# A change to a kernel

A Trainium2 kernel in raw Bass. Each change is traced through the code before it is run; then its result is given, and at the end why.

## The inputs

From the reference program:

~~~python
D_MODEL = 2048
BATCH = 1
SEQ = 1024
DEPTH = 2
CHUNK = 64
WINDOW = 128
WINDOW_CHUNKS = WINDOW // CHUNK
HEAD_DIM = 64
N_Q_HEADS = 16
N_KV_HEADS = 2
Q_PER_KV = N_Q_HEADS // N_KV_HEADS
D_ATTN = N_Q_HEADS * HEAD_DIM
D_KV = N_KV_HEADS * HEAD_DIM
D_RNN = 1024
N_RNN_BLOCKS = 16
RNN_BLOCK = D_RNN // N_RNN_BLOCKS
D_MIX = D_ATTN + D_RNN
D_IN = D_ATTN + 2 * D_KV + D_ATTN + D_RNN + D_RNN
CONV_WIDTH = 4
LRU_C = 8.0
ROPE_THETA = 10000.0
EPS = 1e-6
NEG_INF = -1e30
kernel_name = "hymba_swa_sink_rglru_hybrid"
_drawn_inputs = setup_inputs
def setup_inputs(seed: int = 0) -> dict:
    key = jax.random.key(seed)
    ks = jax.random.split(key, 16)
    f32 = jnp.float32
    x = jax.random.normal(ks[0], (BATCH, SEQ, D_MODEL), f32)
    norm_gain = 1.0 + 0.01 * jax.random.normal(ks[1], (DEPTH, D_MODEL), f32)
    w_in = jax.random.normal(ks[2], (DEPTH, D_MODEL, D_IN), f32) * D_MODEL ** -0.5
    conv_w = jax.random.normal(ks[3], (DEPTH, CONV_WIDTH, D_RNN), f32) * CONV_WIDTH ** -0.5
    conv_b = 0.01 * jax.random.normal(ks[4], (DEPTH, D_RNN), f32)
    w_rgate = jax.random.normal(ks[5], (DEPTH, N_RNN_BLOCKS, RNN_BLOCK, RNN_BLOCK), f32) * RNN_BLOCK ** -0.5
    b_rgate = 0.01 * jax.random.normal(ks[6], (DEPTH, D_RNN), f32)
    w_igate = jax.random.normal(ks[7], (DEPTH, N_RNN_BLOCKS, RNN_BLOCK, RNN_BLOCK), f32) * RNN_BLOCK ** -0.5
    b_igate = 0.01 * jax.random.normal(ks[8], (DEPTH, D_RNN), f32)
    a_c = jax.random.uniform(ks[9], (DEPTH, D_RNN), f32, minval=0.9, maxval=0.999)
    a0 = a_c ** (1.0 / LRU_C)
    lru_param = jnp.log(a0) - jnp.log1p(-a0)
    sinks = jax.random.normal(ks[10], (DEPTH, N_Q_HEADS), f32)
    w_out = jax.random.normal(ks[11], (DEPTH, D_MIX, D_MODEL), f32) * D_MIX ** -0.5
    final_gain = 1.0 + 0.01 * jax.random.normal(ks[12], (D_MODEL,), f32)
    return {"x": x, "norm_gain": norm_gain, "w_in": w_in, "conv_w": conv_w, "conv_b": conv_b,
            "w_rgate": w_rgate, "b_rgate": b_rgate, "w_igate": w_igate, "b_igate": b_igate,
            "lru_param": lru_param, "sinks": sinks, "w_out": w_out, "final_gain": final_gain}
def setup_inputs(seed=0):
    import zlib
    import numpy as np
    out = dict(_drawn_inputs(seed))
    spreads = {}
    factors = {'norm_gain': 8.0,
     'b_rgate': 8.0,
     'b_igate': 8.0,
     'sinks': 8.0,
     'final_gain': 33.621,
     'conv_b': 3.488}
    for name, (base, spread) in spreads.items():
        noise = np.random.default_rng([zlib.crc32(name.encode()), seed]).standard_normal(out[name].shape)
        drawn = base * np.exp(spread * noise) if base else spread * noise
        out[name] = __import__('jax').numpy.asarray(drawn.astype(out[name].dtype))
    for name, factor in factors.items():
        out[name] = (out[name] * factor).astype(out[name].dtype)
    return out
~~~

## The kernel

This version passes the check below. Parts that the changes do not touch are left out, as marked.

~~~python
from contextlib import ExitStack
import numpy as np
import concourse.bass as bass
from concourse import mybir
F32 = mybir.dt.float32
F32R = mybir.dt.float32r
ALU = mybir.AluOpType
ACT = mybir.ActivationFunctionType
AX_X = mybir.AxisListType.X
P = 128
DEPTH = 2
D = 2048
SEQ = 1024
TOK = 512
HALVES = SEQ // TOK
HD = 64
CH = 64
NCH = TOK // CH
KT = D // P
AT = 8
RT = 8
NKV = 2
TPK = AT // NKV
CW = 4
GW = 256
KU = 2
UPG = KT // KU
# ... lines 28 to 35 stand in the diff
STORES_A = ((0, 4), (4, 8), (8, 12), (12, 16))
# ... lines 37 to 39 left out
LAST = HALVES - 1
# ... lines 41 to 51 left out
STREAM = [(g, j) for j in range(5) for g in range(2)] + [(g, j) for g in range(2) for j in range(5, UPG)]
# ... lines 53 to 62 stand in the diff
LEAD = ((0, 0, 0, None), (1, 0, 1, 1), (3, 1, 1, 0), (2, 1, 0, 2))
LATE_OF = ((4, 0, 0, None), (5, 0, 1, None), (6, 1, 0, 3))
A11, S2, S3, S1, A12, S4, A22, A21 = range(8)
WHOLE = {A11: 0, A12: 1, A21: 2, A22: 3}
# ... lines 67 to 84 stand in the diff
    new = [("plain", *STREAM[s])] if s < 2 * UPG else beats_of(h, l, s // UPG)[s % UPG]
    BEAT[at] = list(range(len(UNIT), len(UNIT) + len(new)))
# ... lines 87 to 101 stand in the diff
def after(test):
    return 1 + max(n for n, unit in enumerate(UNIT) if test(*unit))
# ... lines 104 to 107 left out
LED = [(h, l, g) for h in range(HALVES) for l in range(DEPTH) for g in SEVEN[h, l]]
LED_AT = [[after(lambda *u: u == (h, l, "lead", g, b)) for h, l, g in LED] for b in range(4)]
# ... lines 110 to 118 stand in the diff
    return STREAM.index((GROUPS.index((what, t // 2)), UPG - 1)) + 1
SS = (12, 2)
# ... lines 121 to 127 stand in the diff
VAL = [v + 14 for v in VISIT[:NP]]
SB = 32
# ... lines 130 to 149 stand in the diff
XS = O0 + (OG - 1) * UPG + 1
GATES = [(what, 2 * g + m) for what, g in GROUPS if what in ("ga", "gr") for m in range(2)]
G0 = [slot_of(*gate) + 2 * (gate[1] % 2) for gate in GATES]
G1 = [max(G0[n] + 2, R0[t] + 14 if what == "gr" else VISIT[NP // 2 * (t // TPK + 1) + 1] + 4 + t % 2)
      for n, (what, t) in enumerate(GATES)]
# ... lines 155 to 157 left out
def build(nc, xt, w, blocks, gates, par, fgain, cossin, ident, out):
    with ExitStack() as ctx:
        def sb(name, shape, dt=F32):
            return ctx.enter_context(nc.sbuf_tensor(name, [P, *shape], dt))
        def over(name, at, shape, dt=F32R):
            return nc.alloc_sbuf_tensor_at(name, [P, *shape], dt, offset=at)
        def sem(name):
            return ctx.enter_context(nc.semaphore(name))
        operand = sb("operand", [KT, 2, TOK], F32R)
        x = sb("x", [KT, TOK])
        x_end = nc.sbuf_base
        mixed = sb("mixed", [KT, TOK])
# ... lines 170 to 177 stand in the diff
        tab = sb("tab", [2, TOK])
        xcut = sb("xcut", [2, TOK], F32R)
# ... lines 180 to 184 left out
        xr = sb("xr", [CW - 1 + TOK])
# ... lines 186 to 213 left out
        xsum = {zone: [over(f"xsum_{zone}{i}", t_at[zone][i], [2, 4, HT]) for i in range(NPAIR)] for zone in t_at}
        xraw = {zone: [over(f"xraw_{zone}{i}", t_at[zone][i] + (1 - HI_PART[zone][i]) * t_size // 2, [4, HT], F32)
# ... lines 216 to 221 stand in the diff
                q[:, 0, :, :, :].rearrange("p b t c -> p (b t c)")[:, 0:KB * HD].rearrange("p (n d) -> p n d", n=KB)]
        scaled_a = mixed[:, 0:KT // 2, :].rearrange("p k t -> p (k t)").rearrange("p (k t) -> p k t", k=KT)
        proj = [ctx.enter_context(nc.psum_tensor(f"proj{i}", [P, TOK], F32)) for i in range(4)]
# ... lines 225 to 231 left out
        w_in = [sem(f"w_in{i}") for i in range(RING)]
        gain_in = sem("gain_in")
        pars_in = sem("pars_in")
# ... lines 235 to 244 stand in the diff
        ss_done = sem("ss_done")
# ... lines 246 to 250 left out
        w_hi = sem("w_hi")
# ... lines 252 to 273 left out
        w_lo = sem("w_lo")
# ... lines 275 to 321 left out
        block = ctx.enter_context(nc.Block())
# ... lines 323 to 333 left out
        def at_t(h, l, zone, n):
            return NPAIR * ZONES.index((h, l, zone)) + n + 1
        def source(n):
# ... lines 337 to 342 stand in the diff
            return sums[SUMS[what], l, g].rearrange("r (q c) -> (r q) c", c=TOK)
        def batch_of(l, g):
            return next(n for n, (bl, first, size) in enumerate(BATCH) if bl == l and g - first in range(size))
        def bank_of(l, tile):
            return proj[2 * ((l * (PG + OG) + tile // 2) % 2) + tile % 2]
        def per_layer(h, l, count, n):
            return h * (DEPTH * count) + (l * count + n)
        def gate_buf(n):
            return mixed[:, KT - 2 + n, :] if n < 2 else gy[:, n % 2, :]
        def last_bank(half, m):
            return proj[2 * ((DEPTH * (PG + OG) - 1 + half) % 2) + m]
# ... lines 354 to 360 left out
        def _(sp_):
            def x_load(h, i):
                if i == 0:
                    for k in range(2):
# ... lines 365 to 407 stand in the diff
                                sp_.dma_start(out[h - 1, :, a:b, :], x[:, a:b, :]).then_inc(stored[a // 4], 16)
                        if s + 8 in R0:
                            j = R0.index(s + 8)
                            n = l * RT + j
                            sp_.wait_ge(gw_lo, h * (DEPTH * RT) + (n + 1))
                            sp_.dma_start(gw[:, n % GRING, :, :], gates[l, j]).then_inc(gw_in[n % GRING], 16)
                        if l == 1 and s == O0 + 12 and h == LAST:
                            sp_.wait_ge(v_done, per_layer(h, l, NP, NP))
                            sp_.dma_start(idn, ident).then_inc(idn_in, 16)
                        if l == 1 and s == O0 + 12 and h < LAST:
                            sp_.wait_ge(op_lo, at_op(h, 1, 1, KT - 1))
                            sp_.wait_ge(xsum_done, at_t(h, 1, "out", NPAIR - 1))
                            for i in range(KT // 4):
                                x_load(h + 1, i)
                        if l == 1 and s == O0 + (OG - 1) * UPG + 4 and h < LAST:
# ... lines 423 to 428 stand in the diff
            for a, b in STORES_F:
                sp_.wait_ge(fin_act, (b + 1) // 2)
                sp_.wait_ge(fin_dve, b // 2)
# ... lines 432 to 434 left out
            sp_.wait_ge(out_done_s, 16 * (len(STORES_A) + len(STORES_F)))
            for n in stored:
                sp_.wait_ge(n, 16 * LAST)
        @block.gpsimd
        def _(pool):
# ... lines 440 to 456 left out
            for n in range(len(BATCH) + 1):
# ... lines 458 to 477 left out
                if before:
                    pool.wait_ge(built[S4], 32 * n)
        @block.tensor
        def _(pe):
# ... lines 482 to 484 left out
            pe.sem_inc(s_done, 1)
# ... lines 486 to 493 stand in the diff
                if n == BEAT[h, l, 0][0]:
                    pe.wait_ge(evac, h * (DEPTH * TILES) + (l * TILES + 2))
                if g in SEVEN[h, l] and kind == "late" and j == 0:
# ... lines 497 to 522 stand in the diff
                zone = zone_of(g)
                what, m, half, t = (LEAD if kind == "lead" else LATE_OF)[j]
                if t is not None and g == next(i for i in SEVEN[h, l] if zone_of(i) == zone):
                    pe.wait_ge(xsum_lo, at_t(h, l, zone, NPAIR - 1))
                for i, pair in enumerate(JS[zone]):
                    for p, (a, b) in enumerate(((0, 0), (0, 1), (1, 0))):
# ... lines 529 to 534 left out
                        last = pe.matmul(bank_of(l, 2 * g + m)[:, HT * half:HT * half + HT],
                                         wcut[:, n % RING, a, P * i:P * i + P], src,
                                         start=(kind == "lead" and j % 2 == 0 and (i, p) == (0, 0)),
# ... lines 538 to 546 stand in the diff
                    k = KU * j + kk
# ... lines 548 to 554 stand in the diff
                if half == 0 or i < RING or i == UPG - 1:
                    last.then_inc(unit_done, 1)
# ... lines 557 to 559 left out
            def first_units():
                pe.wait_ge(evac, 4)
                for k in range(KU):
                    for s in range(2):
                        for a, b in ((0, 0), (0, 1), (1, 0)):
# ... lines 565 to 571 left out
                            for m in range(2):
                                c = k * GW + m * P
                                last = pe.matmul(proj[2 * s + m][:, :], wcut[:, s, a, c:c + P], operand[:, k, b, :],
# ... lines 575 to 610 left out
            def values(h, l, p):
                kv = 2 * p // NCH
                pe.wait_ge(pt_done, per_layer(h, l, NP, p + 1))
                if 2 * p % NCH == 0:
                    pe.wait_ge(vkey_dve, per_layer(h, l, 2 * WB, WB * (kv + 1)))
                    pe.wait_ge(vkey_act, per_layer(h, l, 2 * WB, WB * (kv + 1)))
                pe.wait_ge(exp_done, per_layer(h, l, 9 * NP, 9 * min(p + 2, NP)))
                if p > 0:
                    pe.wait_ge(attn_done, per_layer(h, l, 4 * NP, 4 * p))
                else:
                    pe.wait_ge(root_done, 3 * h + l + 1)
                gates_read = sum(r + 7 < VAL[p] for r in R0)
                if gates_read:
                    pe.wait_ge(i_done, per_layer(h, l, 2 * RT, 2 * gates_read))
                for b in range(WB):
                    for t in range(TPK):
                        for i in range(2):
                            rows = slice(SB * t, SB * t + SB)
                            c = (2 * p + i) % NCH
                            last = pe.matmul(ps_v[HD * i:HD * i + HD, t, :, :], vkey[kv][rows, 2 * c + b, :],
                                             probT[rows, :, i, :, SB * b:SB * b + SB], start=b == 0, stop=b == WB - 1)
                last.then_inc(v_done, 1)
# ... lines 633 to 674 left out
            def token_squares(part, src):
                for c in range(HT // P):
                    last = pe.matmul(ps_tok, src[:, HT + P * c:HT + P * c + P], pick[:, 1 - c:3 - c],
                                     start=(part, c) == (0, 0), stop=(part, c) == (2, 1))
                return last
            def fin_transposes(n):
# ... lines 681 to 693 left out
                for k in range(4):
                    t0 = HT + P * c
                    last = pe.transpose(fin_bank(n)[:, P * k:P * k + P], x[:, 4 * g + k, t0:t0 + P], idn[:, :])
# ... lines 697 to 707 left out
        @block.scalar
# ... lines 709 to 721 stand in the diff
                if zone == "out" and i >= 2:
                    act.wait_ge(op_lo, at_op(h, l, 1, AT + RT // 2 * (i - 1) - 1))
                act.activation(xsum[zone][i][:, HI_PART[zone][i], :, :], xraw[zone][i][:, :, :],
                               ACT.Copy).then_inc(xsum_hi, 1)
            def lead_copy_out(h, l, g):
                n = LED.index((h, l, g))
                act.wait_ge(unit_done, LED_AT[1][n])
# ... lines 729 to 823 left out
            def exponent(h, l, p, i):
# ... lines 825 to 830 left out
                for odd in range(2):
                    for pair in range(2):
                        act.activation(prob[:, odd, i, pair, :], ps_s[:, odd, i, pair, :], ACT.Exp, scale=HD ** -0.5,
                                       bias=stat[:, 1, odd, i, pair:pair + 1],
                                       accum_out=stat[:, 3, odd, i, pair:pair + 1]).then_inc(exp_done, 1)
# ... lines 836 to 842 stand in the diff
                        t0 = CH * (c + i)
                        act.activation(mixed[HD * odd:HD * odd + HD, TPK * kv:TPK * kv + TPK, t0:t0 + CH],
                                       ps_v[HD * i:HD * i + HD, :, odd, :], ACT.Copy).then_inc(attn_done, 1)
            def gate_weights_hi(h, l, j):
# ... lines 847 to 849 left out
                act.activation(gwcut[:, :, 0, :], gw[:, n % GRING, :, :], ACT.Copy).then_inc(gw_hi, 1)
# ... lines 851 to 900 left out
            for h in range(HALVES):
# ... lines 902 to 912 stand in the diff
# ... lines 913 to 928 left out
                        if h > 0 and l == 0 and s == SS_OUT - 1:
# ... lines 930 to 936 stand in the diff
                            if l == 0 and s == SQ_AT[k]:
                                square(h, 0, k)
# ... lines 939 to 945 stand in the diff
# ... lines 946 to 980 left out
# ... lines 981 to 987 stand in the diff
# ... lines 988 to 990 left out
                        for g in range(OG - 1):
                            late = LATE if g == OG - 2 and l == DEPTH - 1 and h == LAST else 0
# ... lines 993 to 998 left out
                        for g in SEVEN[h, l]:
# ... lines 1000 to 1008 stand in the diff
                if half == 0:
                    act.wait_ge(acc_done, at_acc(LAST, DEPTH * KT + k - 1))
# ... lines 1011 to 1014 left out
            weight_hi(TOTAL)
# ... lines 1016 to 1022 stand in the diff
# ... lines 1023 to 1030 left out
        def _(dve):
# ... lines 1032 to 1041 left out
            def mark(ins):
                ins.then_inc(step, 1)
# ... lines 1044 to 1051 stand in the diff
                pair = KU * JS[zone][i]
# ... lines 1053 to 1055 left out
                if zone == "in":
                    src = x if l == 1 else mixed
# ... lines 1058 to 1064 stand in the diff
                        for k in (pair, pair + 1):
                            dve.wait_ge(x_sem(k), 16 * (h + 1))
                        if h > 0:
                            dve.wait_ge(stored[T_ROOM[i]], 16 * h)
# ... lines 1069 to 1248 left out
            def conv(h, l, j):
                group_done(h, l, tile_of("xr", j))
                dve.wait_ge(conv_done, per_layer(h, l, RT, j))
                dve.tensor_copy(xr[:, 0:CW - 1], chist[:, l, j, :])
                dve.tensor_tensor(xr[:, CW - 1:], bank_of(l, tile_of("xr", j))[:, :], rstd[:, :], ALU.mult).then_inc(evac, 1)
                dve.wait_ge(evac, at_evac(h, l, tile_of("xr", j)))
                dve.tensor_copy(chist[:, l, j, :], xr[:, TOK:TOK + CW - 1])
# ... lines 1256 to 1283 left out
            def lru_m2(h, l, j):
                dve.wait_ge(a_done, per_layer(h, l, 3 * RT, 3 * j + 3))
# ... lines 1286 to 1292 stand in the diff
                                       ALU.mult, ALU.add).then_inc(scan_done, 1)
# ... lines 1294 to 1301 stand in the diff
                dve.wait_ge(abs_done, 1)
# ... lines 1303 to 1316 left out
                dve.tensor_scalar(sinks, sinks, HD ** 0.5, None, ALU.mult).then_inc(dve_set, 1)
# ... lines 1318 to 1324 stand in the diff
            x_lo(-1, DEPTH, 1)
# ... lines 1326 to 1330 left out
            for h in range(HALVES):
                for l in range(DEPTH):
                    for s in range(SLOTS):
# ... lines 1334 to 1339 left out
                        for g in range(OG - 1):
                            late = LATE if g == OG - 2 and l == DEPTH - 1 and h == LAST else 0
                            if s == O0 + UPG * (g + 1) + late:
# ... lines 1343 to 1353 stand in the diff
                                for n in range(NPAIR):
# ... lines 1355 to 1377 left out
                        if s - 4 in R0:
# ... lines 1379 to 1385 stand in the diff
                            for k in (KT - 2, KT - 1):
# ... lines 1387 to 1398 left out
                                scale_out(h - 1, k)
# ... lines 1400 to 1406 stand in the diff
# ... lines 1407 to 1431 left out
                                gated(h, l, n)
# ... lines 1433 to 1444 stand in the diff
                        for g in range(OG - 1):
                            late = LATE if g == OG - 2 and l == DEPTH - 1 and h == LAST else 0
                            if s == O0 + UPG * (g + 1) + 1 + late:
# ... lines 1448 to 1456 stand in the diff
                dve.tensor_tensor(x[:, t, part], last_bank(half, t % 2)[:, 0:HT], x[:, t, part],
                                  ALU.add).then_inc(fin_res, 1)
            def half_scale(i):
                dve.wait_ge(gained, LAST * KT + 2 * i + 2)
                to = rout[:, 0:HT].unsqueeze(1).to_broadcast([P, 2, HT])
                dve.tensor_tensor(scaled_a[:, 2 * i:2 * i + 2, :], x[:, 2 * i:2 * i + 2, 0:HT], to,
                                  ALU.mult).then_inc(half_out, 2)
# ... lines 1464 to 1473 left out
            dve.wait_ge(half_recip, 1)
# ... lines 1475 to 1484 stand in the diff
                half_scale(i)
# ... lines 1486 to 1516 left out
    xt = arr(x)[0].T.reshape(KT, P, HALVES, TOK).transpose(2, 1, 0, 3)
# ... lines 1518 to 1522 left out
    blocks = pairs.reshape(DEPTH, PG + OG, NPAIR, P, KU, 2, P).transpose(5, 4, 0, 1, 3, 2, 6)
    blocks = blocks.reshape(4, DEPTH, PG + OG, P // 4, 4 * TOK)
# ... lines 1525 to 1535 left out
    arrays = {"xt": xt, "w": w, "blocks": blocks, "gates": gates, "par": par, "fgain": tiles(final_gain),
              "cossin": rope_tables(), "ident": np.eye(P, dtype=np.float32)}
# ... lines 1538 to 1546 left out
    last = y[LAST].reshape(-1)
    first = last[:HT * D].reshape(P, KT, HT).transpose(2, 1, 0).reshape(HT, D)
    return np.ascontiguousarray(np.concatenate([early, first, last[HT * D:].reshape(HT, D)])[None])
~~~

## The check

Each version is built for the chip and then run in the instruction-level simulator with its race detector on. The run must end, and the outputs must be finite and agree with the reference within bounds. A version can fail by a data race, a semaphore race, a deadlock, NaN or inf, wrong values, a read of memory that it has not written, or a refusal by the build. The simulator fills memory that was never written with NaN and refuses most reads of bytes that still belong to an earlier tile.

## Change 1, to the kernel above

~~~diff
--- before.py
+++ after.py
@@ -28,8 +28,9 @@
 PG = 17
 OG = 8
 SLOTS = (PG + OG) * UPG
-RING = 4
-AHEAD = RING - 1
+RING = 6
+AHEAD = 3
+X_FIRST = 4
 HT = TOK // 2
 FIN = [(2 * i + m, c) for i in range(KT // 8) for c in range(HT // P) for m in range(2)]
 NF = len(FIN)
@@ -53,10 +54,9 @@
 STREAM += [(g, j) for g in range(2, PG + OG) for j in range(UPG)]
 X_EARLY = 8
 WARM = 9
-IN_FIRST = {(0, 0): 6, (0, 1): 4, (1, 0): 7, (1, 1): 4}
 IN_LAST = 15
-SEVEN = {(h, l): (*range(IN_FIRST[h, l], IN_LAST + 1),
-                  *range(PG + 2, PG + (7 if (h, l) == (LAST, DEPTH - 1) else 8)))
+IN_SEVEN = {(0, 0): (), (0, 1): (), (1, 0): range(7, IN_LAST + 1), (1, 1): range(7, IN_LAST + 1)}
+SEVEN = {(h, l): (*IN_SEVEN[h, l], *range(PG + 2, PG + (7 if (h, l) == (LAST, DEPTH - 1) else 8)))
          for h in range(HALVES) for l in range(DEPTH)}
 NPAIR = 4
 JS = {"in": (0, 1, 4, 5), "out": (0, 1, 2, 3)}
@@ -67,18 +67,30 @@
 SUMS = {S1: 0, S3: 1, S2: 2, S4: 3}
 def zone_of(g):
     return "in" if g < PG else "out"
+BUILT = [sorted({g for h in range(HALVES) for g in SEVEN[h, l]}) for l in range(DEPTH)]
+BLOCKS = (0, 2, 1, 3)
 def beats_of(h, l, g):
     mine, ahead = g in SEVEN[h, l], g + 1 in SEVEN[h, l]
-    p = [("plain", g, j) for j in range(UPG) if not mine or j not in JS[zone_of(g)]]
+    blocks = g in BUILT[l] and zone_of(g) == "in"
+    p = [("plain", g, j) for j in range(UPG) if not (mine or blocks) or j not in JS[zone_of(g)]]
     a = [("lead", g + 1, b) for b in range(4)]
     t = [("late", g, b) for b in range(3)]
+    if blocks and not mine:
+        p = [("block", g, b) for b in BLOCKS] + p
     if mine and ahead:
-        return [t[:2], p[:1], p[1:2], t[2:], a[:2], a[2:], p[2:3], p[3:]]
+        return [t[:2], p[:1], p[1:2], p[2:3], a[:2], a[2:], t[2:], p[3:]]
     if mine:
         return [t[:1], t[1:2], p[:1], t[2:], p[1:2], [], p[2:3], p[3:]]
     if ahead:
-        return [p[:1], p[1:2], p[2:3], [p[3], a[0]], [p[4], a[1]], [p[5], a[2]], a[3:], p[6:]]
+        return [p[:1], p[1:2], p[2:3], p[3:4], [p[4], a[0]], [p[5], a[1]], a[2:], p[6:]]
     return [[n] for n in p]
+def key_of(l, kind, g, j):
+    what = {"lead": LEAD, "late": LATE_OF}[kind][j][0] if kind in ("lead", "late") else None
+    if kind == "plain":
+        return ("plain", l, g, j)
+    if kind == "block":
+        return ("block", l, g, j)
+    return ("block", l, g, WHOLE[what]) if what in WHOLE else ("sum", l, g, SUMS[what])
 UNIT, BEAT, CUM = [], {}, {}
 for at in ((h, l, s) for h in range(HALVES) for l in range(DEPTH) for s in range(SLOTS)):
     h, l, s = at
@@ -87,15 +99,20 @@
     UNIT += [(h, l, *n) for n in new]
     CUM[at] = len(UNIT)
 TOTAL = len(UNIT)
-FIRST_PLAIN = {}
+FIRST_PLAIN, TOUCHED = {}, {}
 for n, (h, l, kind, g, j) in enumerate(UNIT):
     if kind == "plain":
         FIRST_PLAIN.setdefault((h, l, g), n)
+    TOUCHED.setdefault((h, l, g), n)
 def sums_at(h, l, g):
     return UPG * (g - 1) + (6 if g - 1 in SEVEN[h, l] else 7)
+def half_sum_at(h, l, g):
+    return UPG * (g - 1) + (5 if g - 1 in SEVEN[h, l] else 6)
 def tiles_read(kind, g, j):
     if kind == "plain":
         return {KU * j, KU * j + 1}
+    if kind == "block":
+        return {KU * i + j % 2 for i in JS[zone_of(g)]}
     if (kind, j) == ("lead", 0):
         return {KU * i for i in JS[zone_of(g)]}
     return {KU * i + 1 for i in JS[zone_of(g)]} if kind == "late" and j < 2 else set()
@@ -110,9 +127,22 @@
 ZONES = [(h, l, zone) for h in range(HALVES) for l in range(DEPTH) for zone in JS
          if any(zone_of(g) == zone for g in SEVEN[h, l])]
 TURNED = {at: after(lambda *u: u[:2] == at[:2] and zone_of(u[3]) == at[2] and u[2] != "plain") for at in ZONES}
-BUILT = [sorted({g for h in range(HALVES) for g in SEVEN[h, l]}) for l in range(DEPTH)]
 BATCH = [(l, g, 1 + (g + 1 in BUILT[l])) for l in range(DEPTH) for g in BUILT[l]
          if (g - max([0] + [n + 1 for n in range(g) if n not in BUILT[l]])) % 2 == 0]
+BATCH.sort(key=lambda batch: batch[1] < PG)
+KEYS = []
+CUT_AT = {}
+for n, (h, l, kind, g, j) in enumerate(UNIT):
+    if h == 0 and zone_of(g) == "in" and g in BUILT[l] and (kind, j) != ("block", WHOLE[A21]):
+        CUT_AT[key_of(l, kind, g, j)] = n
+        KEYS.append(key_of(l, kind, g, j))
+READY = {n for n, (h, l, *unit) in enumerate(UNIT) if h > 0 and key_of(l, *unit) in CUT_AT}
+STORED = sorted(CUT_AT.values())
+SPLIT = [n for n in range(TOTAL + UPG - RING) if n not in READY]
+SPLIT_NO = {n: i + 1 for i, n in enumerate(SPLIT)}
+X_BACK = [(0, 0), (1, 0), (1, 1)]
+def stores_through(n):
+    return sum(m % RING == n % RING for m in STORED if m <= n)
 def tile_of(what, t):
     return 2 * GROUPS.index((what, t // 2)) + t % 2
 def slot_of(what, t):
@@ -121,7 +151,7 @@
 SS_OUT = 3
 KV_EV = 13
 VT_TR = 18
-Q_AT = [2 * UPG + UPG * (t // 2) + 2 * (t % 2) for t in range(AT)]
+Q_AT = [2 * UPG + 4 * t for t in range(AT)]
 NB = NCH * NKV
 NP = NB // 2
 VISIT = [36 + UPG * p for p in range(NP + 2)]
@@ -130,20 +160,19 @@
 KB = (CH + TOK) // SB
 WB = P // SB
 V_AT = (20, VISIT[NP // 2 - 1] + 2)
-XR_EV = [slot_of("xr", j) + 2 * (j % 2) for j in range(RT)]
+XR_EV = [[slot_of("xr", j) + (6, 2)[h] * (j % 2) for j in range(RT)] for h in range(HALVES)]
 R0 = [slot_of("xr", j) + 8 * (j % 2) for j in range(RT)]
 MS = 129
 TAB_LD = 70
 T_AT = {(h, l, "out"): (126, 128, 136, 143) for h in range(HALVES) for l in range(DEPTH)}
-T_AT.update({(0, 0, "in"): (24, 26, 28, 30), (0, 1, "in"): (6, 7, 9, 11), (1, 0, "in"): (25, 33, 41, 49),
-             (1, 1, "in"): (6, 7, 9, 11)})
+T_AT.update({(1, 0, "in"): (25, 33, 41, 49), (1, 1, "in"): (6, 7, 9, 11)})
 T_ORDER = {(h, l, "out"): (0, 1, 2, 3) for h in range(HALVES) for l in range(DEPTH)}
 T_ORDER.update({(h, l, "in"): ((2, 0, 3, 1), (0, 1, 2, 3))[l] for h in range(HALVES) for l in range(DEPTH)})
 T_ROOM = (1, 3, 0, 2)
 HI_PART = {"in": (0, 0, 0, 1), "out": (0, 0, 0, 0)}
 SPILL = (1, 3, 0, 2)
 SPILL_AT = 1
-RELOAD = UPG * IN_LAST + 5
+RELOAD = UPG * IN_LAST + 7
 START_SUMS = 8
 XQ = 166
 LATE = 5
@@ -170,8 +199,8 @@
         mixed_end = nc.sbuf_base
         q = sb("q", [NKV, TOK // SB, TPK, SB])
         q_end = nc.sbuf_base
-        wraw = sb("wraw", [RING, KU * GW])
         wcut = sb("wcut", [RING, 2, KU * GW], F32R)
+        wall = over("wall", nc.sbuf_base - 4 * RING * 2 * KU * GW, [RING, 2, KU * GW], F32)
         kboth = sb("kboth", [NKV, CH + TOK])
         vfeat = sb("vfeat", [CH + TOK])
         vturn = sb("vturn", [CH + TOK])
@@ -216,6 +245,7 @@
                        for i in range(NPAIR)] for zone in t_at}
         sums = nc.dram_tensor("weight_sums", (4, DEPTH, PG + OG, P // 4, 4 * TOK), F32).ap()
         x_kept = nc.dram_tensor("x_kept", (4, P, KT // 4 * TOK), F32).ap()
+        cuts = nc.dram_tensor("weight_cuts", (len(KEYS), P, 2 * KU * GW), F32).ap()
         rout = mu
         rtok = sb("rtok", [HT // P])
         vkey = [mixed[:, TPK:TPK + 3, :].rearrange("p k t -> p (k t)")[:, 0:KB * HD].rearrange("p (n d) -> p n d", n=KB),
@@ -235,10 +265,11 @@
         par_in = sem("par_in")
         idn_in = sem("idn_in")
         x_in = [sem(f"x_in{i}") for i in range(KT // 2 + 1)]
-        xres_in = sem("xres_in")
+        xres_in = [sem(f"xres_in{i}") for i in range(KT // 2)]
         tab_in = sem("tab_in")
         gw_in = [sem(f"gw_in{i}") for i in range(GRING)]
         built = {n: sem(f"built{n}") for n in SUMS}
+        cut_out = [sem(f"cut_out{i}") for i in range(RING)]
         kept = [sem(f"kept{i}") for i in range(4)]
         stored = [sem(f"stored{i}") for i in range(4)]
         unit_done = sem("unit_done")
@@ -337,6 +368,8 @@
             h, l, kind, g, j = UNIT[n]
             if kind == "plain":
                 return w[l, g, j]
+            if kind == "block":
+                return blocks[j, l, g].rearrange("r (q c) -> (r q) c", c=TOK)
             what = (LEAD if kind == "lead" else LATE_OF)[j][0]
             if what in WHOLE:
                 return blocks[WHOLE[what], l, g].rearrange("r (q c) -> (r q) c", c=TOK)
@@ -365,43 +398,69 @@
                         sp_.dma_start(mixed[:, k, :], xt[h, :, k, :]).then_inc(x_sem(k), 16)
                 else:
                     sp_.dma_start(mixed[:, 2 * i:2 * i + 2, :], xt[h, :, 2 * i:2 * i + 2, :]).then_inc(x_in[i], 16)
+            def w_load(n):
+                at = n if n < TOTAL else n - UPG
+                h, l, kind, g, j = UNIT[at]
+                what = {"lead": LEAD, "late": LATE_OF}[kind][j][0] if kind in ("lead", "late") else None
+                if what in SUMS:
+                    sp_.wait_ge(built[what], 32 * (batch_of(l, g) + 1))
+                if n in READY:
+                    from_n = CUT_AT[key_of(l, kind, g, j)]
+                    sp_.wait_ge(cut_out[from_n % RING], 16 * stores_through(from_n))
+                    sp_.dma_start(wcut[:, n % RING, :, :].rearrange("p a c -> p (a c)").bitcast(F32),
+                                  cuts[KEYS.index(key_of(l, kind, g, j))]).then_inc(w_in[n % RING], 16)
+                    return
+                sp_.dma_start(wall[:, n % RING, 1, :], source(at)).then_inc(w_in[n % RING], 16)
             sp_.dma_start(mixed[:, 0, :], xt[0, :, 0, :]).then_inc(x_sem(0), 16)
-            sp_.dma_start(wraw[:, 0, :], source(0)).then_inc(w_in[0], 16)
-            sp_.dma_start(wraw[:, 1, :], source(1)).then_inc(w_in[1], 16)
+            w_load(0)
+            w_load(1)
             sp_.dma_start(mixed[:, 1, :], xt[0, :, 1, :]).then_inc(x_sem(1), 16)
-            sp_.dma_start(wraw[:, 2, :], source(2)).then_inc(w_in[2], 16)
+            w_load(2)
             x_load(0, 1)
-            sp_.dma_start(wraw[:, 3, :], source(3)).then_inc(w_in[3], 16)
+            w_load(3)
             x_load(0, 2)
+            w_load(4)
+            x_load(0, 3)
+            w_load(5)
+            for i in range(4, KT // 2):
+                x_load(0, i)
             for h in range(HALVES):
                 for l in range(DEPTH):
                     for s in range(SLOTS):
                         for u in BEAT[h, l, s]:
-                            next_u = u + RING if u + RING < TOTAL else u + RING - UPG
-                            kind, g, j = UNIT[next_u][2:]
-                            what = {"lead": LEAD, "late": LATE_OF}[kind][j][0] if kind != "plain" else None
-                            sp_.wait_ge(w_lo, u + 1)
-                            if h == 0 and what in SUMS:
-                                sp_.wait_ge(built[what], 32 * (batch_of(UNIT[next_u][1], g) + 1))
-                            sp_.dma_start(wraw[:, u % RING, :], source(next_u)).then_inc(w_in[u % RING], 16)
-                        if (h, l) == (0, 0) and s + 3 < KT // 2:
-                            x_load(0, s + 3)
+                            if u + RING < TOTAL:
+                                sp_.wait_ge(unit_done, u + 1)
+                                if u in STORED:
+                                    sp_.wait_ge(cut_out[u % RING], 16 * stores_through(u))
+                                w_load(u + RING)
+                            if u + 2 in STORED:
+                                sp_.wait_ge(w_lo, SPLIT_NO[u + 2])
+                                sp_.dma_start(cuts[KEYS.index(key_of(l, *UNIT[u + 2][2:]))],
+                                              wcut[:, (u + 2) % RING, :, :].rearrange("p a c -> p (a c)").bitcast(F32)
+                                              ).then_inc(cut_out[(u + 2) % RING], 16)
                         if l == 0 and s in (4, TAB_LD):
                             sp_.wait_ge(q_done, per_layer(h, s // TAB_LD, AT, 1))
                             sp_.dma_start(tab[:, 0, :], cossin[0, h]).then_inc(tab_in, 16)
                             sp_.dma_start(tab[:, 1, :], cossin[1, h]).then_inc(tab_in, 16)
-                        if l == 1 and s - SPILL_AT in range(4):
+                        if (h, l, "in") in ZONES and l == 1 and s - SPILL_AT in range(4):
                             i = SPILL[s - SPILL_AT]
                             sp_.wait_ge(evac, at_evac(h, 0, tile_of("o", 4 * i + 3)))
                             sp_.dma_start(x_kept[i], x[:, 4 * i:4 * i + 4, :].rearrange("p k t -> p (k t)")
                                           ).then_inc(kept[i], 16)
-                        if s == RELOAD:
-                            sp_.wait_ge(unit_done, TURNED[h, l, "in"])
-                            if l == 0:
-                                sp_.dma_start(x[:, :, :], xt[h]).then_inc(xres_in, 16)
-                            else:
-                                sp_.dma_start(x[:, :, :].rearrange("p (i k) t -> p i (k t)", i=4),
-                                              x_kept.rearrange("i p c -> p i c")).then_inc(xres_in, 16)
+                        for i in range(KT // 2):
+                            if (h, l) in X_BACK and s == RELOAD + 2 * i:
+                                if (h, l, "in") in ZONES:
+                                    sp_.wait_ge(unit_done, TURNED[h, l, "in"])
+                                if l == 0:
+                                    if h > 0:
+                                        sp_.wait_ge(stored[i // 2], 16 * h)
+                                    sp_.dma_start(x[:, 2 * i:2 * i + 2, :], xt[h, :, 2 * i:2 * i + 2, :]
+                                                  ).then_inc(xres_in[i], 16)
+                                else:
+                                    sp_.wait_ge(kept[i // 2], 16 * sum(at < (h, l) for at in X_BACK if at[1] == 1) + 16)
+                                    half = i % 2 * 2 * TOK
+                                    sp_.dma_start(x[:, 2 * i:2 * i + 2, :].rearrange("p k t -> p (k t)"),
+                                                  x_kept[i // 2, :, half:half + 2 * TOK]).then_inc(xres_in[i], 16)
                         for a, b in STORES_W:
                             if h > 0 and l == 0 and s == NS + 2 * b:
                                 sp_.wait_ge(scaled, (h - 1) * KT + b)
@@ -423,6 +482,9 @@
                             sp_.wait_ge(unit_done, TURNED[h, 1, "out"])
                             for i in range(KT // 4, KT // 2):
                                 x_load(h + 1, i)
+            for n in range(TOTAL, TOTAL + UPG - RING):
+                sp_.wait_ge(unit_done, n + 1)
+                w_load(n)
             for a, b in STORES_A:
                 sp_.wait_ge(half_out, b)
                 sp_.dma_start(out_half[:, a:b, :], scaled_a[:, a:b, :]).then_inc(out_done_s, 16)
@@ -486,8 +548,8 @@
             pe.sem_inc(g_done, 2 * GRING)
             def next_bank(n):
                 h, l, kind, g, j = UNIT[n]
-                if n > 0 and UNIT[n - 1][:2] == (h, l) and j == 0 and (kind == "lead" or (kind == "plain" and
-                                                                                     g not in SEVEN[h, l])):
+                if n > 0 and UNIT[n - 1][:2] == (h, l) and j == 0 and n == TOUCHED[h, l, g] and (kind == "lead" or (kind in ("plain", "block")
+                                                                                     and g not in SEVEN[h, l])):
                     pe.wait_ge(evac, h * (DEPTH * TILES) + (l * TILES + 2 * g + 2))
             def unit(n):
                 h, l, kind, g, j = UNIT[n]
@@ -497,26 +559,31 @@
                     pe.wait_ge(lead_done, 3 * LED.index((h, l, g)) + 1)
                 if g in SEVEN[h, l] and kind == "plain" and n == FIRST_PLAIN[h, l, g]:
                     pe.wait_ge(lead_back, LED.index((h, l, g)) + 1)
-                pe.wait_ge(w_lo, n + 1)
-                if kind == "plain":
+                if n in READY:
+                    pe.wait_ge(w_in[n % RING], 16 * (n // RING + 1))
+                else:
+                    pe.wait_ge(w_lo, SPLIT_NO[n])
+                if kind in ("plain", "block"):
                     last = whole(n)
                 else:
                     last = halved(n)
                 last.then_inc(unit_done, 1)
             def whole(n):
                 h, l, kind, g, j = UNIT[n]
-                for kk in range(KU):
-                    k = KU * j + kk
-                    if g in (0, PG):
+                if kind == "plain":
+                    parts = [(KU * j + kk, m, kk * GW + m * P) for kk in range(KU) for m in range(2)]
+                else:
+                    parts = [(KU * pair + j % 2, j // 2, P * i) for i, pair in enumerate(JS[zone_of(g)])]
+                for k, m, c in parts:
+                    if g in (0, PG) and m == 0:
                         pe.wait_ge(op_lo, at_op(h, l, g // PG, k))
-                    for m in range(2):
-                        c = kk * GW + m * P
-                        for i, (a, b) in enumerate(((0, 0), (0, 1), (1, 0))):
-                            if (kk, m, i) == (KU - 1, 1, 2) and n + 1 < TOTAL:
-                                next_bank(n + 1)
-                            last = pe.matmul(bank_of(l, 2 * g + m)[:, :], wcut[:, n % RING, a, c:c + P],
-                                             operand[:, k, b, :], start=(k == 0 and i == 0),
-                                             stop=(k == KT - 1 and i == 2), skip_group_check=g in SEVEN[h, l])
+                    for i, (a, b) in enumerate(((0, 0), (0, 1), (1, 0))):
+                        if (k, m, c) == parts[-1] and i == 2 and n + 1 < TOTAL:
+                            next_bank(n + 1)
+                        last = pe.matmul(bank_of(l, 2 * g + m)[:, :], wcut[:, n % RING, a, c:c + P],
+                                         operand[:, k, b, :],
+                                         start=(i == 0 and k == 0),
+                                         stop=(k == KT - 1 and i == 2), skip_group_check=g in SEVEN[h, l])
                 return last
             def halved(n):
                 h, l, kind, g, j = UNIT[n]
@@ -538,9 +605,10 @@
                                          stop=(kind == "lead" and (i, p) == (NPAIR - 1, 2)), skip_group_check=True)
                 return last
             def half_unit(i, half, tiles=(0, 1)):
-                j = (i + RING * half) % UPG
+                j = (i + (UPG - RING) * half) % UPG
+                slot = (TOTAL + j - (UPG if half == 0 or j >= UPG - RING else 0)) % RING
                 if (half == 0 or i >= RING) and 0 in tiles:
-                    pe.wait_ge(w_lo, TOTAL - UPG + i + 1 + half * (UPG - RING))
+                    pe.wait_ge(w_lo, SPLIT_NO[TOTAL + i - (RING if half else UPG)])
                 elif i == 0:
                     pe.wait_ge(evac, at_evac(LAST, DEPTH - 1, TILES - 3))
                 for kk in range(KU):
@@ -548,7 +616,7 @@
                     for m in tiles:
                         c = kk * GW + m * P
                         for n, (a, b) in enumerate(((0, 0), (0, 1), (1, 0))):
-                            last = pe.matmul(last_bank(half, m)[:, 0:HT], wcut[:, (TOTAL + j) % RING, a, c:c + P],
+                            last = pe.matmul(last_bank(half, m)[:, 0:HT], wcut[:, slot, a, c:c + P],
                                              operand[:, k, b, HT * half:HT * half + HT],
                                              start=(i == 0 and kk == 0 and n == 0),
                                              stop=(i == UPG - 1 and kk == KU - 1 and n == 2))
@@ -709,13 +777,9 @@
         def _(act):
             def weight_hi(u):
                 act.wait_ge(w_in[u % RING], 16 * (u // RING + 1))
-                if u >= TOTAL:
-                    act.wait_ge(unit_done, u + 1)
-                elif u >= RING:
-                    act.wait_ge(unit_done, u - RING + 1)
                 if u == 1:
                     act.wait_ge(w_hi, 1)
-                act.activation(wcut[:, u % RING, 0, :], wraw[:, u % RING, :], ACT.Copy).then_inc(w_hi, 1)
+                act.activation(wcut[:, u % RING, 0, :], wall[:, u % RING, 1, :], ACT.Copy).then_inc(w_hi, 1)
             def xsum_cut_hi(h, l, zone, n):
                 i = T_ORDER[h, l, zone][n]
                 act.wait_ge(xsum_done, at_t(h, l, zone, n))
@@ -836,7 +900,7 @@
             def attn_out(h, l, p):
                 kv, c = 2 * p // NCH, 2 * p % NCH
                 act.wait_ge(v_done, per_layer(h, l, NP, p + 1))
-                if l == 0 and p == 0:
+                if l == 0 and p == 0 and (h, l, "in") in ZONES:
                     act.wait_ge(xsum_done, at_t(h, l, "in", NPAIR - 1))
                 for i in range(2):
                     for odd in range(2):
@@ -902,11 +966,11 @@
                 for l in range(DEPTH):
                     for s in range(SLOTS):
                         for u in BEAT[h, l, s][:1]:
-                            if u > 0 and u + AHEAD < TOTAL:
+                            if u > 0 and u + AHEAD < TOTAL and u + AHEAD not in READY:
                                 weight_hi(u + AHEAD)
-                                act.wait_ge(w_hi, u + AHEAD + 1)
+                                act.wait_ge(w_hi, SPLIT_NO[u + AHEAD])
                         for g in SEVEN[h, l]:
-                            if s == UPG * (g - 1) + 5:
+                            if s == half_sum_at(h, l, g):
                                 lead_copy_out(h, l, g)
                         for zone in JS:
                             if (h, l, zone) in ZONES:
@@ -930,7 +994,7 @@
                             squares_hi(h - 1, DEPTH)
                         if h > 0 and l == 0 and s == SS_OUT + 1:
                             root(h - 1, DEPTH)
-                        for k in range(X_EARLY if h else RING, KT):
+                        for k in range(X_EARLY if h else X_FIRST, KT):
                             if l == 0 and s == XH_AT[k]:
                                 x_hi(h, 0, k)
                         for k in range(X_EARLY if h else 0, KT):
@@ -939,7 +1003,8 @@
                         if l == 1 and s == 0:
                             for k in (KT - 2, KT - 1):
                                 square(h, 1, k)
-                            for k in (KT - 2, KT - 1):
+                        for k in range(X_EARLY, KT):
+                            if l == 1 and s == (k - X_EARLY) // 2:
                                 x_hi(h, 1, k)
                         if h == 0 and l == 0 and s == SS[0]:
                             act.wait_ge(par_in, 16)
@@ -981,7 +1046,7 @@
                         for k in range(KT):
                             if s == (MS + k // 2 if k < KT - 2 else MS + 10 + 2 * (k % 2)):
                                 mixed_hi(h, l, k)
-                            if s == XS + k // 2 and k < (KT - 2, X_EARLY)[l] and (l == 0 or h < LAST):
+                            if s == XS + k // 2 and k < X_EARLY and (l == 0 or h < LAST):
                                 x_hi(h, l + 1, k)
                             if l == 1 and h < LAST and k < X_EARLY and s == XQ + 2 * k:
                                 early_square(h, k)
@@ -1000,9 +1065,9 @@
                             if s == sums_at(h, l, g):
                                 lead_copy_back(h, l, g)
                         for u in BEAT[h, l, s][1:]:
-                            if u + AHEAD < TOTAL:
+                            if u + AHEAD < TOTAL and u + AHEAD not in READY:
                                 weight_hi(u + AHEAD)
-                                act.wait_ge(w_hi, u + AHEAD + 1)
+                                act.wait_ge(w_hi, SPLIT_NO[u + AHEAD])
             act.activation(eps[:, 1:2], eps[:, 0:1], ACT.Sqrt)
             def last_square(half, k):
                 act.wait_ge(fin_res, 2 * half + k % 2 + 1)
@@ -1016,7 +1081,7 @@
             act.wait_ge(half_ss, 1)
             act.wait_ge(scan_done, per_layer(LAST, DEPTH - 1, RT, RT))
             act.activation(rout[:, 0:HT], ps_half, ACT.Sqrt, scale=1.0 / D, bias=eps[:, 0:1]).then_inc(half_root, 1)
-            for i in range(1, RING):
+            for i in range(1, UPG - RING):
                 weight_hi(TOTAL + i)
             for k in (KT - 2, KT - 1):
                 last_square(1, k)
@@ -1044,8 +1109,8 @@
                 count[0] += 1
                 dve.wait_ge(step, 1 + count[0])
             def weight_lo(u):
-                dve.wait_ge(w_hi, u + 1)
-                dve.tensor_tensor(wcut[:, u % RING, 1, :], wraw[:, u % RING, :],
+                dve.wait_ge(w_hi, SPLIT_NO[u])
+                dve.tensor_tensor(wcut[:, u % RING, 1, :], wall[:, u % RING, 1, :],
                                   wcut[:, u % RING, 0, :].bitcast(F32), ALU.subtract).then_inc(w_lo, 1)
             def operand_sums(h, l, zone, n):
                 i = T_ORDER[h, l, zone][n]
@@ -1058,7 +1123,7 @@
                     first, second = src[:, pair, :], src[:, pair + 1, :]
                     g1, g2 = (pars[:, l, C_GAIN + k:C_GAIN + k + 1] for k in (pair, pair + 1))
                     if l == 1:
-                        dve.wait_ge(kept[T_ROOM[i]], 16 * (h + 1))
+                        dve.wait_ge(kept[T_ROOM[i]], 16 * sum(at <= (h, l) for at in X_BACK if at[1] == 1))
                         dve.wait_ge(op_lo, at_op(h, l, 0, KT - 1))
                         dve.wait_ge(acc_done, at_acc(h, KT * 2))
                     else:
@@ -1286,7 +1351,7 @@
                 dve.scalar_tensor_tensor(mu[:, :], r_in, 1.0, mu[:, :], ALU.add, ALU.mult).then_inc(m2_done, 1)
             def lru_scan(h, l, j):
                 dve.wait_ge(mult_done, per_layer(h, l, RT, j + 1))
-                if l == 0 and j == 0:
+                if l == 0 and j == 0 and (h, l, "in") in ZONES:
                     dve.wait_ge(xsum_done, at_t(h, l, "in", NPAIR - 1))
                 mark(dve.tensor_tensor(i_in[j % 2], i_in[j % 2], mu[:, :], ALU.mult))
                 dve.tensor_tensor_scan(mixed[:, AT + j, :], acc[:, :], i_in[j % 2], hlast[:, l, j:j + 1],
@@ -1294,8 +1359,8 @@
                 dve.wait_ge(scan_done, per_layer(h, l, RT, j + 1))
                 dve.tensor_copy(hlast[:, l, j:j + 1], mixed[:, AT + j, TOK - 1:TOK])
             def residual(h, l, t):
-                if t == 0:
-                    dve.wait_ge(xres_in, per_layer(h, l, 16, 16))
+                if t % 2 == 0 and (h, l) in X_BACK:
+                    dve.wait_ge(xres_in[t // 2], 16 * X_BACK.index((h, l)) + 16)
                 group_done(h, l, tile_of("o", t))
                 dve.tensor_tensor(x[:, t, :], bank_of(l, tile_of("o", t))[:, :], x[:, t, :], ALU.add).then_inc(evac, 1)
             def decay_table():
@@ -1318,7 +1383,7 @@
                 dve.tensor_scalar(biases, biases, 0.5, None, ALU.mult).then_inc(dve_set, 1)
                 dve.wait_ge(dve_set, 4)
             dve.wait_ge(w_in[0], 16)
-            dve.tensor_copy(wcut[:, 0, 0, :], wraw[:, 0, :]).then_inc(w_hi, 1)
+            dve.tensor_copy(wcut[:, 0, 0, :], wall[:, 0, 1, :]).then_inc(w_hi, 1)
             x_lo(-1, DEPTH, 0)
             weight_lo(0)
             weight_lo(1)
@@ -1343,11 +1408,11 @@
                                 residual(h, l, 2 * g)
                                 residual(h, l, 2 * g + 1)
                         for u in BEAT[h, l, s][:1]:
-                            if u > 0 and u + AHEAD < TOTAL:
+                            if u > 0 and u + AHEAD < TOTAL and u + AHEAD not in READY:
                                 weight_lo(u + AHEAD)
-                                dve.wait_ge(w_lo, u + AHEAD + 1)
+                                dve.wait_ge(w_lo, SPLIT_NO[u + AHEAD])
                         for g in SEVEN[h, l]:
-                            if s == UPG * (g - 1) + 5:
+                            if s == half_sum_at(h, l, g):
                                 lead_half_sum(h, l, g)
                         for zone in JS:
                             if (h, l, zone) in ZONES:
@@ -1379,7 +1444,7 @@
                             conv_lo(h, l, R0.index(s - 4))
                         if s - 3 in R0:
                             gate_weights_lo(h, l, R0.index(s - 3))
-                        for k in range(X_EARLY if h else RING, KT):
+                        for k in range(X_EARLY if h else X_FIRST, KT):
                             if l == 0 and s == XH_AT[k]:
                                 x_lo(h, 0, k)
                         if h > 0 and l == 0 and s == 1:
@@ -1400,7 +1465,8 @@
                         if l == 1 and s == 0:
                             for t in (KT - 2, KT - 1):
                                 add_square(h, 1, t)
-                            for k in (KT - 2, KT - 1):
+                        for k in range(X_EARLY, KT):
+                            if l == 1 and s == (k - X_EARLY) // 2:
                                 x_lo(h, 1, k)
                         if s == SS[l] - 1:
                             squares_lo(h, l)
@@ -1433,12 +1499,12 @@
                         for j in range(RT):
                             if s == R0[j] + 13:
                                 lru_scan(h, l, j)
-                        if s in XR_EV:
-                            conv(h, l, XR_EV.index(s))
+                        if s in XR_EV[h]:
+                            conv(h, l, XR_EV[h].index(s))
                         for k in range(KT):
                             if s == (MS + k // 2 if k < KT - 2 else MS + 10 + 2 * (k % 2)):
                                 mixed_lo(h, l, k)
-                            if s == XS + k // 2 and k < (KT - 2, X_EARLY)[l] and (l == 0 or h < LAST):
+                            if s == XS + k // 2 and k < X_EARLY and (l == 0 or h < LAST):
                                 x_lo(h, l + 1, k)
                             if l == 1 and h < LAST and 0 < k < X_EARLY and s == XQ + 2 * k:
                                 add_early_square(h, k)
@@ -1448,9 +1514,9 @@
                                 add_square(h, l + 1, 2 * g)
                                 add_square(h, l + 1, 2 * g + 1)
                         for u in BEAT[h, l, s][1:]:
-                            if u + AHEAD < TOTAL:
+                            if u + AHEAD < TOTAL and u + AHEAD not in READY:
                                 weight_lo(u + AHEAD)
-                                dve.wait_ge(w_lo, u + AHEAD + 1)
+                                dve.wait_ge(w_lo, SPLIT_NO[u + AHEAD])
             def last_residual(half, t):
                 dve.wait_ge(unit_done, TOTAL + half * (RING + 1 + t % 2))
                 part = slice(HT * half, HT * half + HT)
@@ -1475,10 +1541,7 @@
             weight_lo(TOTAL + 1)
             for i in range(2):
                 half_scale(i)
-            weight_lo(TOTAL + 2)
-            half_scale(2)
-            weight_lo(TOTAL + 3)
-            for i in range(3, KT // 2 - 3):
+            for i in range(2, KT // 2 - 3):
                 half_scale(i)
             last_residual(1, KT - 2)
             for i in range(KT // 2 - 3, KT // 2 - 1):
~~~

### Trace

1. Hunks in order.
 - RING goes 4 to 6, AHEAD stays 3, X_FIRST is 4. SEVEN loses its "in" groups in half 0.
 - beats_of gains "block" units and other beat positions; key_of, half_sum_at and TOUCHED are new.
 - BATCH is sorted. KEYS, CUT_AT, READY, STORED, SPLIT and X_BACK are new. Q_AT, XR_EV, T_AT and RELOAD move.
 - wraw goes, wall overlays wcut, and DRAM cuts is new. Semaphores cut_out (6) and xres_in (8) are added.
 - sync: w_load, stores of cuts, x reload in eight pieces, and loads TOTAL and TOTAL+1 after the loops.
 - PE: w_in or w_lo waits, whole() for blocks, half_unit slots.
 - ACT and DVE: wall sources, SPLIT_NO counts, later x_hi/x_lo for k>=8, waits guarded by ZONES.

2. Space. wraw was 4*512*4 = 8192 bytes and wcut 16384. wcut is now 6*2*512*4 = 24576, so the total is unchanged. wall starts at `nc.sbuf_base - 4 * RING * 2 * KU * GW`, 24576 bytes below the end of wcut, and so covers it exactly. The raw weight lands in part 1, ACT writes part 0 from it, and DVE subtracts in place in part 1. DVE waits `w_hi, SPLIT_NO[u]`, so ACT's read of part 1 precedes the overwrite.

3. Does dropping ACT's unit_done wait open a write over a slot that PE still reads? ACT waits `w_in[u % RING], 16*(u//RING+1)`. The load of u=10 (slot 4) is issued after `unit_done, 5`, which means unit 4 is finished. Prelude loads 0 to 5 fill untouched slots. Each slot has one load in flight, because load n+6 waits for unit n, which itself waited on w_in or w_lo. The count of w_in is therefore exact.

4. Split counters. READY units get neither weight_hi nor weight_lo. Both engines skip with the same test, and the first unit of a beat followed by `[1:]` keeps u ascending. SPLIT_NO is the rank among the rest, so w_hi and w_lo match it. Units 0 to 3 are cut in the prelude, partly unprinted; the first loop trip is u=1, cutting 4.

5. Cuts. STORED holds half 0, zone "in", groups 7 to 15, all well inside a layer, so `key_of(l, *UNIT[u+2][2:])` uses the right l. The store waits `w_lo, SPLIT_NO[u+2]`; DVE cut u+2 at beat u-1. No cycle forms, since sync has already loaded u+6. Before refilling the slot of u it waits `cut_out[u % RING], 16*stores_through(u)`, so each cut_out has one store in flight. A READY load waits the same count for its origin, which orders the DRAM write before the read. The completion count, not queue order, supplies this, as the Trainium skill's DMA page requires. Row width 2*512 = 1024 floats fits on both sides. The bitcast to F32 keeps dtypes equal, so no cast arises on the sync queue. PE then reads bytes that ACT and DVE had already written as F32R. The Trainium skill does not say that a copied F32R value is refused.

6. Keys in half 1. Group 9 needs A11, A12, A22 (blocks 0, 1, 3), three sums, and plain j = 2,3,6,7. Half 0 stored blocks 0, 1, 3 and those four plains; block 2 is left out and never asked for. Sums are not READY and wait `built[what], 32*(batch_of+1)`, now in every half. BATCH order changes both the builder's list and batch_of's index together. Lines 458 to 477 are left out.

7. Block arithmetic. The host transpose (5,4,...) makes block b equal m=b//2, kk=b%2, with pair i at columns P*i. whole() takes k = KU*pair + j%2, m = j//2, c = P*i, which agrees. For block 0, i=0 has k=0 and starts bank m=0. Block 2 starts bank m=1. Blocks 1 and 3 begin at k=1 with no start. The last plain j=7 holds k=15 and stops both banks. Does any start clear a partial sum? Each bank sees k=0 first and once, so none does.

8. Bank reuse. next_bank fires for n == TOUCHED with j == 0; a block group begins with block 0, so the wait stands. Q_AT gives 16,20,...,44: tile 1 at 20 is ahead of group 3 at 24, and tile 3 at 28 precedes VISIT 36. The table reload at 70 comes after 44. XR_EV puts odd tiles of half 0 at +6, still under the +8 of bank reuse and before R0 at +8.

9. Beats with leads. In group 18 the leads fall in beats 4, 5 and 6 (two). The half sum is at 6, after lead 1; the full sum is at 7. For a "mine" group the leads are in beats 4 and 5, the half sum at 5, the sum at 6. half_sum_at and sums_at match. At the half sum, weights reach three units past the beat's first, so PE can finish the leads awaited.

10. Removed waits on xsum_done in half 0. attn_out writes mixed 0..7, which DVE's x_lo read. v_done comes from PE, which earlier waited op_lo for all k at g=0, so x_lo is complete. lru_scan writes 8..15 on DVE; ACT's squares are covered through the root that conv's rstd needs. at_t is not called for the missing zones in any printed line.

11. x. In (0,0) pieces load at 127..141, ahead of residual at 144. In (0,1) nothing spoils x and nothing reloads it. In (1,1) the spill count is 16: DVE waits 16*1 and the reload waits 0+16. The offset i%2*1024 addresses the right half of 2048. In (1,0) each piece waits stored[i//2] at 16. residual waits 16*(index+1), giving 16, 32, 48 for the three entries. The x_hi and x_lo calls for k 8..15 move to slots 0..3 of layer 1, ascending; PE needs k=8 only at about slot 8.

12. Tail. Half 0 uses slots TOTAL-8+j. Half 1 runs j=2..7,0,1. Its j=2 sits in slot (TOTAL-6)%6, and i=0 there raises unit_done to TOTAL+1, which frees that slot for load TOTAL (j=0). Load TOTAL+1 waits TOTAL+2. PE at i=6 waits SPLIT_NO[TOTAL], at i=7 SPLIT_NO[TOTAL+1]. Increments in half 1 are six, then the last unit's, so RING+1+t%2 gives 7 and 8 if tiles are issued separately; that call is left out. Do sync's two waits before STORES_A form a cycle? They need only PE's i=0 and i=1, which wait on evac and held slots, so none closes.

13. Weighing. No printed fault is certain. The riskiest access is the reload of cut weights into wcut with only w_in before PE reads; `sp_.wait_ge(cut_out[from_n % RING], 16 * stores_through(from_n))` closes the DRAM side and `unit_done, u + 1` the slot side. Residual risk lies in unprinted prelude and Pool lines and in a builder rule on F32R operands. The forecast is a pass.

Verdict before the run: it passes the check (chance of passing: 72 in 100).

### Result

The version passed the check.

## Why change 1 passed

A near version read memory that it had not written, or went out of bounds:

~~~text
RuntimeError: Attempt to read data for sbuf tensor wall_49 (id: 11) accessed memory that's potentially conflicting with
  - wcut (line 190, 
~~~

From that version to this one:

~~~diff
--- before.py
+++ after.py
@@ -403,10 +403,10 @@
                 h, l, kind, g, j = UNIT[at]
                 what = {"lead": LEAD, "late": LATE_OF}[kind][j][0] if kind in ("lead", "late") else None
-                if h == 0 and what in SUMS:
+                if what in SUMS:
                     sp_.wait_ge(built[what], 32 * (batch_of(l, g) + 1))
                 if n in READY:
                     from_n = CUT_AT[key_of(l, kind, g, j)]
                     sp_.wait_ge(cut_out[from_n % RING], 16 * stores_through(from_n))
-                    sp_.dma_start(wall[:, n % RING, :, :].rearrange("p a c -> p (a c)"),
+                    sp_.dma_start(wcut[:, n % RING, :, :].rearrange("p a c -> p (a c)").bitcast(F32),
                                   cuts[KEYS.index(key_of(l, kind, g, j))]).then_inc(w_in[n % RING], 16)
                     return
@@ -437,5 +437,5 @@
                                 sp_.wait_ge(w_lo, SPLIT_NO[u + 2])
                                 sp_.dma_start(cuts[KEYS.index(key_of(l, *UNIT[u + 2][2:]))],
-                                              wall[:, (u + 2) % RING, :, :].rearrange("p a c -> p (a c)")
+                                              wcut[:, (u + 2) % RING, :, :].rearrange("p a c -> p (a c)").bitcast(F32)
                                               ).then_inc(cut_out[(u + 2) % RING], 16)
                         if l == 0 and s in (4, TAB_LD):
~~~

The place most likely to break is the double naming of one 24576-byte region. `wall` (F32) overlays `wcut` (F32R), and the simulator refuses a read under one name of bytes last written under the other. The rule comes from the message and from what the section on the check says, not from a skill page.

For a split unit the DMA writes `wall[:, n % RING, 1, :]`. ACT and DVE read that name, then write parts 0 and 1 as `wcut`. From there every reader must say `wcut`. PE does, and so does the store, through `wcut[:, (u + 2) % RING, :, :].rearrange("p a c -> p (a c)").bitcast(F32)`. The READY load also writes `wcut`, so PE's next read agrees.

The near version stored from `wall[:, (u + 2) % RING, :, :]` after ACT and DVE had written `wcut`. Its message, a read for `wall_49` conflicting with `wcut`, points to that store by elimination: the other printed reads under `wall`, by ACT and DVE, are unchanged in the version that passed. Its READY load wrote `wall` ahead of PE's `wcut` reads, which by the same rule would be refused too (not run).

The near version also waited for `built` only under `h == 0`. "in" sums are now first loaded in half 1, and their batches sort last, so nothing printed would order that DRAM read after Pool's write (not run). Here `if what in SUMS:` waits in both halves.

On a chip. No chip run of this version is shown, and a pass in the simulator leaves that open.

The trace in hindsight. The slot and DRAM orders of steps 3 and 5 are sound, but no step tests which tensor name last wrote the bytes, the point on which the near version fell. Step 2 checks the overlay's extent and that ACT's read of part 1 precedes DVE's overwrite, but not the names, and step 5 credits the bitcast with "keeps dtypes equal" and misses that the `wcut` name is what the store needs. Step 6 does catch the wait on `built` "in every half".

False step: 6, "three sums". `LEAD` and `LATE_OF` hold S2, S1, S3 and S4, so four sums beside three blocks.

Steps 6, 10 and 12 lean partly on left-out lines (Pool's builder, the prelude, the tail calls). The pass settles for the checker the F32R operand doubt of steps 5 and 13 and the tail's possible cycle.

To carry over. When a raw buffer is overlaid on the buffer cut from it, follow each byte range by name: every read, DMA stores included, should use the tensor that last wrote it, because the simulator refuses most reads under another name. When first use of a built table moves to a later half, check that its wait is not tied to the earlier half.
